# A change to a kernel

A Trainium2 kernel in raw Bass. Each change is traced through the code before it is run; then its result is given, and at the end why.

## The inputs

From the reference program:

~~~python
D_MODEL = 1024
BATCH = 1
SEQ = 256
DEPTH = 1
DEC_BATCH = 1
DEC_SEQ = 2048
PAST_LEN = 256
GRID_W = 64
N_HEADS_A = 8
HEAD_DIM = 64
W_A = N_HEADS_A * HEAD_DIM
W_B = 512
CONV_K = 31
CONV_PAD = CONV_K // 2
WIN_R_MAX = 8
WIN_C = 16
EPS = 1e-6
PROJ_SPLITS = (W_A, 2 * W_A, 3 * W_A, 4 * W_A, 4 * W_A + 2 * W_B, 4 * W_A + 3 * W_B)
D_IN = 4 * W_A + 3 * W_B + 2 * D_MODEL
kernel_name = "gated_natten_conformer_prefix_diffusion"
_drawn_inputs = setup_inputs
def setup_inputs(seed: int = 0) -> dict:
    key = jax.random.key(seed)
    ks = jax.random.split(key, 20)
    n = jax.random.normal
    f32 = jnp.float32
    return {
        "x_prompt": n(ks[0], (BATCH, SEQ, D_MODEL), f32),
        "x_sample": n(ks[1], (DEC_BATCH, DEC_SEQ, D_MODEL), f32),
        "cache_k": n(ks[2], (DEC_BATCH, DEPTH, PAST_LEN, N_HEADS_A, HEAD_DIM), f32),
        "cache_v": n(ks[3], (DEC_BATCH, DEPTH, PAST_LEN, N_HEADS_A, HEAD_DIM), f32),
        "c": n(ks[4], (DEC_BATCH, D_MODEL), f32),
        "c_ctx": n(ks[5], (D_MODEL,), f32),
        "rms_g": 1.0 + 0.1 * n(ks[6], (DEPTH, D_MODEL), f32),
        "w_ada": 0.5 * D_MODEL ** -0.5 * n(ks[7], (DEPTH, D_MODEL, 3 * D_MODEL), f32),
        "b_ada": 0.01 * n(ks[8], (DEPTH, 3 * D_MODEL), f32),
        "w_in": D_MODEL ** -0.5 * n(ks[9], (DEPTH, D_MODEL, D_IN), f32),
        "b_in": 0.01 * n(ks[10], (DEPTH, D_IN), f32),
        "rel_bias": 0.1 * n(ks[11], (DEPTH, N_HEADS_A, 2 * WIN_R_MAX - 1, 2 * WIN_C - 1), f32),
        "dw_w": CONV_K ** -0.5 * n(ks[12], (DEPTH, CONV_K, W_B), f32),
        "dw_b": 0.01 * n(ks[13], (DEPTH, W_B), f32),
        "ln_g": 1.0 + 0.1 * n(ks[14], (DEPTH, W_B), f32),
        "ln_b": 0.01 * n(ks[15], (DEPTH, W_B), f32),
        "w_proj_a": W_A ** -0.5 * n(ks[16], (DEPTH, W_A, D_MODEL), f32),
        "w_proj_b": W_B ** -0.5 * n(ks[17], (DEPTH, W_B, D_MODEL), f32),
        "w_out": D_MODEL ** -0.5 * n(ks[18], (DEPTH, D_MODEL, D_MODEL), f32),
        "final_g": 1.0 + 0.1 * n(ks[19], (D_MODEL,), f32),
    }
def setup_inputs(seed=0):
    import zlib
    import numpy as np
    out = dict(_drawn_inputs(seed))
    spreads = {}
    factors = {'cache_k': 8.0,
     'cache_v': 7.398,
     'b_ada': 4.474,
     'b_in': 6.309,
     'rel_bias': 64.0,
     'dw_b': 8.0,
     'ln_g': 7.644,
     'ln_b': 64.0}
    for name, (base, spread) in spreads.items():
        noise = np.random.default_rng([zlib.crc32(name.encode()), seed]).standard_normal(out[name].shape)
        drawn = base * np.exp(spread * noise) if base else spread * noise
        out[name] = __import__('jax').numpy.asarray(drawn.astype(out[name].dtype))
    for name, factor in factors.items():
        out[name] = (out[name] * factor).astype(out[name].dtype)
    return out
~~~

## The kernel

This version passes the check below. Parts that the changes do not touch are left out, as marked.

~~~python
from contextlib import ExitStack
import numpy as np
import concourse.bass as bass
from concourse import mybir
F32 = mybir.dt.float32
F32R = mybir.dt.float32r
BF16 = mybir.dt.bfloat16
ALU = mybir.AluOpType
ACT = mybir.ActivationFunctionType
AX_X = mybir.AxisListType.X
ds = bass.ds
P = 128
D = 1024
KC = D // P
LAT, CTX = 2048, 256
TOK = LAT + CTX
HEADS, DH = 8, 64
WA = WB = 512
TAPS, PAD = 31, 15
# ... lines 20 to 28 left out
R_BIN, R_DWB, R_LNG, R_LNB, R_RMS, R_BADA, R_C = 0, 44, 48, 52, 56, 64, 88
# ... lines 30 to 59 left out
PAIRS = FIRST + SECOND
# ... lines 61 to 93 left out
    for n, (kind, _) in enumerate(blocks):
        units.append((kind, n))
        before = blocks[n - 1][0] if n else ""
# ... lines 97 to 101 left out
BLOCKS, CUNITS = context_list()
# ... lines 103 to 108 left out
CU_BANK = [(0, 2, 1, 3)[i % 4] for i in range(len(CUNITS))]
SLOT_OF_BLOCK = [(0, 5, 6, 1, 2, 3, 4)[n % 7] for n in range(36)] + [5, 6, 1, 2, 0, 4, 3, 5]
# ... lines 111 to 158 left out
def front_plan():
# ... lines 160 to 165 left out
    for _, u, s in uses:
# ... lines 167 to 212 left out
    p.half, p.before, p.done, p.on_act, p.on_dve, p.full_at = {}, {}, {}, {}, {}, {}
# ... lines 214 to 235 left out
def modulation(nc, io, cst, hT_hi, hT_lo):
# ... lines 237 to 239 left out
    io.q_rows = nc.dram_tensor("q_rows", (HEADS, 2, DH, TOK), F32, kind="Internal").ap()
    io.k_hi, io.k_lo = (nc.dram_tensor(f"k_{h}_rows", (WA, KW), F32, kind="Internal").ap() for h in ("hi", "lo"))
    io.z_rows = nc.dram_tensor("z_rows", (HEADS, 2, DH, TOK // 2), F32, kind="Internal").ap()
# ... lines 243 to 245 left out
    sem = lambda n: ctx.enter_context(nc.semaphore(n))
# ... lines 247 to 249 left out
    WB_AT = [7 * OP, 7 * OP + 28672]
    RAW_AT = WB_AT[1] + 28672
    OUT_AT = RAW_AT + 8192
# ... lines 253 to 262 left out
    x_first = put("x_first", [P, 4, D], WB_AT[0])
# ... lines 264 to 290 left out
    silu_c, ssum, tmp, rstd = small("silu_c", [P, 2 * KC]), small("ssum", [P, 18]), small("rms_tmp", [P, 4]), small("rstd", [P, 18])
# ... lines 292 to 294 left out
    scale1, bias1 = put("scale1", [P, KC, 2], OUT_AT + 1024), put("scale_bias1", [P, KC], OUT_AT + 1024 + 64)
    taps = put("tap_rows", [P, P], OUT_AT + 1536)
    ada_row = put("ada_row", [P, 2, 512], OUT_AT + 2048)
    silu_wide, fold = put("silu_wide", [P, KC, 32], OUT_AT + 6144), put("fold_rows", [P, 2], OUT_AT + 7168)
    table_pad = put("table_pad", [HEADS, BT], U_AT)
    wada = [put(f"w_ada{i}", [P, 2, KC, 256], OP * o) for i, o in enumerate((4, 5, 6, 4))]
    wgate = put("w_gate", [P, KC, 256], HI_AT)
    gacc, grow = put("gate_acc", [P, 2, 256], HI_AT + 8192), put("gate_row", [1, 2, 256], HI_AT + 10240)
    gbias = put("gate_bias", [1, D], HI_AT + 12288)
# ... lines 304 to 310 stand in the diff
    start_in, rows_in = sem("start_in"), sem("rows_in")
    x_sem = {(c, f): sem(f"x_in{c}_{f}") for c, f in ((0, 0), (0, 2), (1, 0), (1, 2), (4, 0))}
    dve_set, tab_move = sem("constants_set"), sem("bias_table_moved")
    ada_in, gate_in, gb_in = [sem(f"weights_in{i}") for i in range(8)], sem("gate_in"), sem("gate_bias_in")
    cols_done, ada_out, ada_mm, ada_sum = sem("columns_done"), sem("rows_out"), sem("ada_turned"), sem("ada_sum")
    sq_done, rms_done, xn_done = sem("sq_done"), sem("rms_done"), sem("xn_done")
    tr_done, hf_done, hi_done, lo_done = sem("tr_done"), sem("hf_done"), sem("h_hi_done"), sem("h_lo_done")
# ... lines 318 to 327 left out
    x_in = {(c, f): (x_sem[c % 2, f], 32) if c in (2, 3) else (x_sem[c, f], 16) for c, f, _ in RMS}
# ... lines 329 to 333 left out
    def bias_of(kind, col):
        if kind == "q":
            return cst.qbias[:, col // P:col // P + 1]
        return cst.cols[:, col // P:col // P + 1]
    def scale_of(kind):
        return -DH ** -0.5 if kind == "q" else 1.0
# ... lines 340 to 351 left out
    def x_tile(c, t):
        if c == 0:
            return x_first[:, t]
        if c == 4:
            return x_ctx[:, t]
        return x_tiles[(4 if c == 3 else 2) + t // 2][:, t % 2]
# ... lines 358 to 363 left out
            return hc_hi[:, k], hc_lo[:, k]
        if c % 2 == 0:
            return a_hi[k // H][:, k % H], a_lo[k // H][:, k % H]
        if k >= H:
            return a_hi[6][:, k - H], a_lo[6][:, k - H]
        return a21_hi[:, k], a21_lo[:, k]
# ... lines 370 to 382 stand in the diff
    def wait_c_free(eng, q, part):
        if q == LAST_B and part in ("C21", "C22"):
            wait_hi_read(eng, pl.last_hi[c_slot(q, part)])
            return
        back = 2 if part == "C12" else 1
# ... lines 388 to 424 left out
        h, before = cx.half[i, role], cx.before[i, role]
# ... lines 426 to 449 left out
    for j, q0 in enumerate(GLU_AT):
        quota = (1, 4, 2) if j >= 4 else (2, 6, 2) if j == 2 else (2, 5, 2)
        left, q, pos = TAPS, q0 + 1, 2 if j else 3
        stop = (GLU_AT[j + 1] + 1, 1) if j % 4 < 3 else (NQ1 - 1, 0) if j < 4 else (LAST_B, 2)
        while left:
# ... lines 455 to 458 left out
            tap_plan[q, pos] = tap_plan.get((q, pos), []) + [(j, TAPS - left + i) for i in range(n)]
# ... lines 460 to 470 left out
    for q, (kind, _, _) in enumerate(PAIRS):
# ... lines 472 to 485 left out
    def load_block(sp, n):
        s, before = SLOT_OF_BLOCK[n], SLOT_BEFORE[n]
# ... lines 488 to 491 left out
        elif s == 3:
            sp.wait_ge(tr_done, F_TR + 24)
# ... lines 494 to 503 left out
    def load_x(sp, c, first):
        at = CHUNKS[c][0] + P * first
        src = (io.x_prompt if c == 4 else io.x_sample[at:at + 2 * P]).rearrange("(t p) d -> p t d", p=P)
        dst = x_first[:, first:first + 2] if c == 0 else x_ctx[:] if c == 4 else x_tiles[(4 if c == 3 else 2) + first // 2][:]
        sp.dma_start(dst, src).then_inc(x_in[c, first][0], 16)
    def store_part(sp, q, part):
        kind, cols = cols_of(q)
# ... lines 511 to 513 left out
        col, c = cols[b], chunks_of(q)[e]
# ... lines 515 to 517 left out
        if kind == "z" or kind == "g":
# ... lines 519 to 522 left out
            if kind == "z" and col < ZA0 + WA:
                head = (col - ZA0) // DH
                for i in range(2):
                    sp.dma_start(io.z_rows[head + i, c % 2, :, 512 * (c // 2):512 * (c // 2) + 512],
                                 stg[DH * i:DH * i + DH, s]).then_inc(out_d[s], 16)
# ... lines 528 to 536 left out
        for i, (done, count, slot) in enumerate(((outs, pl.out_at[q, part], h), (lk, pl.hk_at[q, part], s))):
            sp.wait_ge(done, count)
            if kind == "q":
                head = (col - Q0) // DH
                for j in range(2):
                    sp.dma_start(io.q_rows[head + j, i, :, tok], stg_r[DH * j:DH * j + DH, slot].bitcast(F32)).then_inc(out_d[slot], 16)
# ... lines 543 to 556 left out
    def load_u_ctx(sp, j):
        b = j - 4
        if b:
            sp.wait_ge(tap_done, TAPS * j)
# ... lines 561 to 566 left out
    def store_unit(sp, i):
# ... lines 568 to 573 left out
        if kind in ("q", "k", "ck"):
            for j, r in enumerate(("hi", "lo")):
                h = half[r]
                if kind == "q":
                    head = (col - Q0) // DH
                    for e in range(2):
                        sp.dma_start(io.q_rows[head + e, j, :, LAT:TOK], xo_r[DH * e:DH * e + DH, h].bitcast(F32)).then_inc(xo_d[h], 16)
# ... lines 581 to 585 left out
        tiles = xo[:, h].rearrange("p (t d) -> p t d", t=2)
        if kind == "sk":
            sp.dma_start(io.state_k[:, col - K0:col - K0 + P].rearrange("(t p) d -> p t d", p=P), tiles).then_inc(xo_d[h], 16)
        elif kind == "sv":
            for dst in (io.v[LAT:TOK, col - V0:col - V0 + P], io.state_v[:, col - V0:col - V0 + P]):
                sp.dma_start(dst.rearrange("(t p) d -> p t d", p=P), tiles).then_inc(xo_d[h], 16)
        elif kind == "val":
            sp.dma_start(io.u_ctx[col - GA0:col - GA0 + P], xo[:, h]).then_inc(xo_d[h], 16)
        elif kind == "z" and col < ZA0 + WA:
            head = (col - ZA0) // DH
            for e in range(2):
                for t in range(2):
                    sp.dma_start(io.z_rows[head + e, t, :, LAT // 2:TOK // 2], xo[DH * e:DH * e + DH, h, P * t:P * t + P]
# ... lines 599 to 601 left out
    def front_sync(sp, load_first):
        def load_ada(i):
            if i == 3:
                sp.wait_ge(ada_sum, 1)
            for h in range(2):
                col = h * D + 256 * i
                sp.dma_start(wada[i][:, h], io.w_ada[:, col:col + 256].rearrange("(c p) n -> p c n", p=P)
                             ).then_inc(ada_in[i], 16)
# ... lines 610 to 621 left out
            col = 2 * D + 256 * g
            sp.dma_start(wgate[:], io.w_ada[:, col:col + 256].rearrange("(c p) n -> p c n", p=P)).then_inc(gate_in, 16)
        def store_gate(g):
            sp.wait_ge(grow_done, g + 1)
            sp.dma_start(io.gate[:, 256 * g:256 * g + 256].unsqueeze(0), grow[:]).then_inc(grow_out, 16)
        for r, a in ((0, io.c_ctx), (KC, io.c)):
# ... lines 628 to 635 stand in the diff
        load_ada(2)
        load_first_w(2)
        load_ada(3)
        load_x(sp, 1, 0)
        load_x(sp, 1, 2)
        sp.wait_ge(dve_set, 2)
# ... lines 642 to 747 left out
    def stored_kinds(sp, kinds, za):
        for s in range(8):
            counts = [0]
            for q, (kind, c1, _) in enumerate(PAIRS):
# ... lines 752 to 763 left out
    def front_pool(pool):
        pool.memset(half[:], -0.5).then_inc(rms_done, 1)
        pool.wait_ge(rms_done, 1)
        def inverse_root(j):
# ... lines 768 to 770 left out
            if j:
                pool.wait_ge(rms_done, 2 * j + 1)
            pool.tensor_scalar(tmp[:, 0:w], ssum[:, t], 1.0 / D, EPS, ALU.mult, ALU.add).then_inc(rms_done, 1)
            pool.wait_ge(rms_done, 2 * j + 2)
            pool.tensor_tensor(rstd[:, t], tmp[:, 0:w], half[:, 0:w], ALU.pow).then_inc(rms_done, 1)
# ... lines 776 to 813 left out
    def weight_sum(eng, q, n):
# ... lines 815 to 817 left out
        if n == 1:
            eng.wait_ge(w_in, w_in_at[q])
            if q == 0:
                eng.wait_ge(bw_lod, 4)
                eng.wait_ge(tr_done, F_TR + KC)
# ... lines 823 to 849 left out
    def front_act(act, first_exponents):
        for r, a, n in ((R_BIN, io.b_in, 44), (R_DWB, io.dw_b, 4), (R_LNG, io.ln_g, 4), (R_LNB, io.ln_b, 4),
                        (R_RMS, io.rms_g, 8), (R_BADA, io.b_ada, 24)):
            act.dma_start(rows[r:r + n, :], a.rearrange("(r p) -> r p", p=P)).then_inc(rows_in, 16)
        act.dma_start(taps[0:4 * TAPS, :], io.dw_w.rearrange("k (b p) -> (k b) p", p=P)).then_inc(rows_in, 16)
        act.wait_ge(tr_done, 1)
        act.activation(silu_c[:], ps_c, ACT.Silu).then_inc(ada_out, 1)
        act.wait_ge(dve_set, 1)
        act.activation(silu_wide[:, :, 0:2], ps_c.rearrange("p (g k) -> p k g", g=2), ACT.Silu).then_inc(ada_out, 1)
        sq = [0]
        def row_of(i):
            act.wait_ge(ada_sum, i + 1)
            if i >= 2:
                act.wait_ge(ada_mm, i - 1)
            act.activation(ada_row[:, i % 2], ps_sum[i % 2], ACT.Copy).then_inc(ada_out, 1)
        def squares(c, t):
# ... lines 866 to 869 left out
            act.activation(square[:], x_tile(c, t), ACT.Square, accum_out=ssum[:, 4 * c + t:4 * c + t + 1]).then_inc(sq_done, 1)
            sq[0] += 1
        def first_high(n):
            act.wait_ge(bw_in[n % 2], 16 * (n // 2 + 1))
            act.activation(fw_hi[n][:], fw_raw[n % 2][:], ACT.Copy).then_inc(bw_hid, 1)
        def modulate(s):
            c, k = STEPS[s]
            w, g = CHUNKS[c][1], 0 if c == 4 else 1
            if s < KC and s % 2 == 0:
                act.wait_ge(cols_done, 4 + 3 * (s // 2) + 3)
            act.wait_ge(tr_done, F_TR + s + (2 if c == 4 and s % 2 == 0 else 1))
            act.activation(h_f32(c, k), turn_place(s)[:, 0:w], ACT.Identity,
                           bias=cst.shift[:, k, g:g + 1], scale=cst.scale[:, k, g:g + 1]).then_inc(hf_done, 1)
        def evict_unit(u):
# ... lines 884 to 887 left out
            act.activation(stg[:, u % 5], banks[:, u % 4], ACT.Sigmoid, bias=bias_of("g", G0 + P * n)).then_inc(one_out, 1)
        def high(q, group):
            a, e = W_GROUPS[group]
            b, scale = buf(q), scale_of(PAIRS[q][0])
# ... lines 892 to 896 left out
            if q == 0:
                act.wait_ge(tr_done, F_TR + KC)
# ... lines 899 to 912 left out
            act.activation(w_hi[b][:, a:e], src, ACT.Copy, scale=scale).then_inc(w_hid, 1)
        def s_high(g, i, half_of=None):
# ... lines 915 to 919 left out
            act.activation(a_hi[op][:, part], s_raw[op][:, part], ACT.Copy).then_inc(s_hid, 2 if half_of is None else 1)
        def first_part(q):
            kind, cols = cols_of(q)
            wait_c_free(act, q, "C11")
            act.wait_ge(mm, MM_AT["P1", q])
            act.activation(part_ap(q, "C11"), result_ap(q, banks[:, q % 2]), ACT.Identity, bias=bias_of(kind, cols[0])).then_inc(copied, 1)
        def second_part(q):
            kind, cols = cols_of(q)
            wait_c_free(act, q, "C12")
            act.wait_ge(mm, MM_AT["P6", q])
            act.activation(part_ap(q, "C12"), result_ap(q, banks[:, q % 2]), ACT.Identity, bias=bias_of(kind, cols[1]), scale=-1.0).then_inc(copied, 1)
        def third_part(q):
            kind, cols = cols_of(q)
            wait_c_free(act, q, "C22")
            act.wait_ge(mm, MM_AT["P7", q])
            act.activation(part_ap(q, "C22"), result_ap(q, banks[:, q % 2]), ACT.Identity, bias=bias_of(kind, cols[1]), scale=-1.0).then_inc(copied, 1)
        def fourth_part(q):
            kind, cols = cols_of(q)
            wait_c_free(act, q, "C21")
            act.wait_ge(mm, MM_AT["P4", q])
            act.activation(part_ap(q, "C21"), result_ap(q, banks[:, q % 2]), func_of(kind), bias=bias_of(kind, cols[0])).then_inc(copied, 1)
            if kind in ("q", "k"):
                key_high(q, "C21")
        def key_high(q, part):
            wait_hi_free(act, q, part)
            wait_summed(act, q, part)
            act.activation(stg_r[:, pl.hi_slot[q, part]], slot_ap(q, part), ACT.Copy).then_inc(outs, 1)
        def finish_part(q, part):
            kind, cols = cols_of(q)
# ... lines 949 to 960 left out
        def value_copy(q, part):
# ... lines 962 to 965 left out
            act.activation(stg[:, pl.hi_slot[q, part]], Z, ACT.Copy).then_inc(outs, 1)
        def conv_copy(j):
            w = C1W if j < 4 else C2W
            act.wait_ge(tap_done, TAPS * (j + 1))
# ... lines 970 to 973 left out
            act.activation(acc_sb[:, 0:w], ps_acc[:, 0:w], ACT.Copy).then_inc(conv_c, 1)
        def block_high(n):
            s = SLOT_OF_BLOCK[n]
            act.wait_ge(bw_in[s], 16 * cw_count[n] + (32 if s < 2 else 0))
            act.activation(cw_hi[s][:], cw_raw[s][:], ACT.Copy, scale=scale_of(BLOCKS[n][0])).then_inc(bw_hid, 1)
        def evict_context(i):
# ... lines 980 to 983 left out
            src = banks[:, CU_BANK[i], 0:CTX]
# ... lines 985 to 991 left out
            if kind in ("sk", "ck", "sv"):
                op = act.activation(dst, src, ACT.Copy)
            else:
                op = act.activation(dst, src, func_of(kind), bias=bias_of(kind, col))
            op.then_inc(one_out, 1)
        squares(0, 0)
# ... lines 998 to 1005 stand in the diff
        first_high(1)
        modulate(2)
        modulate(3)
        first_high(2)
        row_of(2)
        modulate(4)
        modulate(5)
        row_of(3)
# ... lines 1014 to 1137 left out
        finish_part(b, "C12")
        fourth_part(a)
        fourth_part(b)
    def front_dve(dve, first_softens):
        dve.memset(silu_wide[:], 0.0).then_inc(dve_set, 1)
        dve.memset(table_pad[:], 0.0).then_inc(dve_set, 1)
# ... lines 1144 to 1156 stand in the diff
            for t in tiles:
                x = x_tile(c, first + t)
                dve.tensor_scalar(x, x, rstd[:, 4 * c + first + t:4 * c + first + t + 1], None, ALU.mult).then_inc(xn_done, 1)
        def first_low(n):
            dve.wait_ge(bw_hid, n + 1)
            dve.tensor_tensor(fw_lo[n][:], fw_raw[n % 2][:], fw_hi[n][:].bitcast(F32), ALU.subtract).then_inc(bw_lod, 1)
        def coefficients(i):
            dve.wait_ge(ada_mm, i + 1)
            if i == 0:
                dve.wait_ge(cols_done, 4)
            k = slice(2 * i, 2 * i + 2)
            wide = lambda a: a.unsqueeze(2).to_broadcast([P, 2, 2])
            dve.tensor_tensor(scale1[:, k], ps_ada[i % 2][:, 1], wide(bias1[:, k]), ALU.add
                              ).then_inc(cols_done, 1)
            dve.tensor_tensor(cst.shift[:, k], ps_ada[i % 2][:, 0],
                              wide(cst.cols[:, R_BADA + 2 * i:R_BADA + 2 * i + 2]), ALU.add).then_inc(cols_done, 1)
            dve.wait_ge(cols_done, 4 + 3 * i + 1)
            dve.tensor_tensor(cst.scale[:, k], scale1[:, k], wide(cst.cols[:, R_RMS + 2 * i:R_RMS + 2 * i + 2]),
                              ALU.mult).then_inc(cols_done, 1)
# ... lines 1176 to 1187 left out
        def low(q, group):
            a, e = W_GROUPS[group]
            b, scale = buf(q), scale_of(PAIRS[q][0])
            dve.wait_ge(w_hid, 4 * q + group + 1)
            if group in (0, 3):
                if q == 0:
                    dve.wait_ge(bw_lod, 4)
                    dve.wait_ge(tr_done, F_TR + KC)
# ... lines 1196 to 1206 left out
            dve.scalar_tensor_tensor(w_lo[b][:, a:e], src, scale, w_hi[b][:, a:e].bitcast(F32), ALU.mult, ALU.subtract
                                     ).then_inc(w_lod, 1)
        def operand_sum(g, name, part_of=None):
            part = slice(0, H) if part_of is None else slice(2 * part_of, 2 * part_of + 2)
            if name == "S1":
                dve.wait_ge(hf_done, 16 if g == 0 else 38 + 2 * part_of)
                dve.wait_ge(tr_done, F_TR + (16 if g == 0 else 40 if part_of else 38))
# ... lines 1214 to 1221 left out
            else:
                dve.wait_ge(s_sum, 8 * g + 2 * S_AT["S2"])
                op = dve.tensor_tensor(s_raw[5][:, part], hf[3][:, part], s_raw[2][:, part], ALU.add)
# ... lines 1225 to 1233 left out
        def sum_11(q):
            dve.wait_ge(mm, MM_AT["P2", q])
            dve.wait_ge(copied, ACT_AT["s1", q])
            dve.tensor_tensor(part_ap(q, "C11"), result_ap(q, Z), part_ap(q, "C11"), ALU.add).then_inc(summed, 1)
        def sum_12(q):
            dve.wait_ge(mm, MM_AT["Q3", q])
            dve.wait_ge(copied, ACT_AT["s2", q])
            dve.tensor_tensor(part_ap(q, "C12"), result_ap(q, banks[:, 2 + q % 2]), part_ap(q, "C12"), ALU.add).then_inc(summed, 1)
        def sum_22(q):
            dve.wait_ge(mm, MM_AT["Q5", q])
            dve.wait_ge(copied, ACT_AT["s3", q])
            dve.tensor_tensor(part_ap(q, "C22"), result_ap(q, banks[:, 2 + q % 2]), part_ap(q, "C22"), ALU.add).then_inc(summed, 1)
        def glu_second(q):
# ... lines 1247 to 1251 left out
            if j:
                dve.wait_ge(tap_done, TAPS * j)
            dve.tensor_tensor(u_buf[:, at:at + 512], slot_ap(q, "C22"), slot_ap(q, "C21"), ALU.mult).then_inc(u_done, 1)
# ... lines 1255 to 1260 left out
        def glu_first(q):
# ... lines 1262 to 1265 left out
            dve.tensor_tensor(u_buf[:, at:at + 512], slot_ap(q, "C12"), glu_gate[:], ALU.mult).then_inc(u_done, 1)
        def tap(j, k):
            w, b = C1W if j < 4 else C2W, j % 4
            src, dst = u_buf[:, k:k + w], ps_acc[:, 0:w]
            by = cst.taps[:, 4 * k + b:4 * k + b + 1]
            if k == 0:
# ... lines 1272 to 1276 left out
                op = dve.tensor_scalar(dst, src, by, cst.cols[:, R_DWB + b:R_DWB + b + 1], ALU.mult, ALU.add)
            else:
                dve.wait_ge(tap_done, TAPS * j + k)
                op = dve.scalar_tensor_tensor(dst, src, by, dst, ALU.mult, ALU.add)
# ... lines 1281 to 1284 left out
        def gate_products(g):
# ... lines 1286 to 1288 left out
            for kc in range(KC):
                for e in range(2):
                    by = silu_c[:, e * KC + kc:e * KC + kc + 1]
                    if kc == 0:
                        op = dve.tensor_scalar(gacc[:, e], wgate[:, kc], by, None, ALU.mult)
                    else:
                        dve.wait_ge(gchain, 16 * g + 2 * (kc - 1) + e + 1)
                        op = dve.scalar_tensor_tensor(gacc[:, e], wgate[:, kc], by, gacc[:, e], ALU.mult, ALU.add)
                    op.then_inc(gchain, 1)
        def gate_bias(g):
# ... lines 1299 to 1302 left out
            dve.tensor_tensor(grow[:], ps_gate[0:1].rearrange("p (e n) -> p e n", e=2),
                              gbias[:, 256 * g:256 * g + 256].unsqueeze(1).to_broadcast([1, 2, 256]), ALU.add).then_inc(grow_done, 1)
        def block_low(n):
            s, scale = SLOT_OF_BLOCK[n], scale_of(BLOCKS[n][0])
            dve.wait_ge(bw_hid, F_W + n + 1)
            dve.scalar_tensor_tensor(cw_lo[s][:], cw_raw[s][:], scale, cw_hi[s][:].bitcast(F32), ALU.mult, ALU.subtract
                                     ).then_inc(bw_lod, 1)
        def evict_context(i):
# ... lines 1311 to 1314 left out
            src = banks[:, CU_BANK[i], 0:CTX]
            if kind == "val":
# ... lines 1317 to 1319 left out
                dve.scalar_tensor_tensor(xo[:, cx.half[i, "out"]], src, bias_of(kind, col),
                                         xo[:, cx.half[CU_AT["gate", n - 1], "sig"]], ALU.add, ALU.mult).then_inc(one_dve, 1)
                return
            wait_half_free(dve, i, "lo")
            dve.wait_ge(one_out, cx.on_act[i])
            hi, lo = xo_r[:, cx.half[i, "hi"]].bitcast(F32), xo_r[:, cx.half[i, "lo"]]
            if kind == "ck":
                op = dve.tensor_tensor(lo, src, hi, ALU.subtract)
            else:
# ... lines 1329 to 1341 stand in the diff
        coefficients(2)
        split(4)
        split(5)
        coefficients(3)
        split(6)
        normalize(2)
        split(7)
        normalize(3)
# ... lines 1350 to 1406 left out
        normalize(4)
# ... lines 1408 to 1421 left out
        for i, (kind, n) in enumerate(CUNITS):
            if BLOCK_UNIT[n] == i:
                if 1 <= n and n + 2 < NB:
                    block_low(n + 2)
                if 4 <= n < 8:
                    normalize(5 + (n - 4) // 2, ((n - 4) % 2,))
                if 12 <= n < 16:
                    normalize(7 + (n - 12) // 2, ((n - 12) % 2,))
# ... lines 1430 to 1462 left out
    def front_pe(pe, first_scores):
        pe.wait_ge(start_in, 48)
        pe.transpose(ps_c, c_rows[:], cst.ident[0:2 * KC, 0:2 * KC]).then_inc(tr_done, 1)
        pe.wait_ge(ada_out, 2)
        pe.wait_ge(dve_set, 4)
        def ada_products(i):
            pe.wait_ge(ada_in[i], 32)
            if i >= 2:
                pe.wait_ge(cols_done, 4 + 3 * (i - 1))
            for r in range(KC // 4):
                for g in range(4):
                    last = pe.matmul(ps_sum[i % 2][32 * g:32 * g + 32], silu_wide[:, 4 * r + g], wada[i][:, :, 4 * r + g],
                                     start=(r == 0), stop=(r == KC // 4 - 1))
            last.then_inc(ada_sum, 1)
        def turn_row(i):
            pe.wait_ge(ada_out, 2 + i + 1)
            for h in range(2):
                for m in range(2):
# ... lines 1481 to 1487 stand in the diff
                pe.wait_ge(xn_done, tiles_before[c])
            if turn_before(s) is not None:
                pe.wait_ge(hf_done, turn_before(s) + 1)
            elif s == 16:
                pe.wait_ge(grow_done, 4)
                pe.wait_ge(hf_done, 16)
            elif s == 24:
                pe.wait_ge(summed, SUM_AT["c11", NQ1 - 1])
                pe.wait_ge(hf_done, 24)
            for t in range(CHUNKS[c][1] // P):
                tr = pe.transpose(turn_place(s)[:, P * t:P * t + P], x_tile(c, t)[:, P * k:P * k + P], cst.ident[:])
            tr.then_inc(tr_done, 1)
        def unit_products(u, k):
            n, c = UNITS[u]
            hi, lo = h_pair(c, k)
            out = banks[:, u % 4]
# ... lines 1504 to 1508 left out
        def step(i, which):
            pe.wait_ge(lo_done, i + 1)
            for u in which:
                if i < KC:
                    pe.wait_ge(bw_lod, UNITS[u][0] + 1)
# ... lines 1514 to 1537 stand in the diff
        step(0, [2])
        step(1, [2])
        turn_row(2)
        step(2, [2])
        step(3, [2])
        ada_products(3)
        turn(7)
        step(4, [0, 1, 2])
        turn_row(3)
        step(5, [0, 1, 2])
        step(6, [0, 1, 2])
        step(7, [0, 1])
        s = KC
        for i, upto in enumerate(TURNED_BY):
            while s < upto:
                turn(s)
                s += 1
            if i == 0:
                step(KC - 1, [2])
            else:
                step(KC - 1 + i, [3, 4, 5])
# ... lines 1559 to 1563 left out
        def product(name, q, start):
            a, b = OP_AT[FACTORS[name][0]], W_AT[FACTORS[name][1]]
            w = buf(q)
            out = banks[:, {"P1": q % 2, "P6": q % 2, "P7": q % 2, "P4": q % 2, "Q5": 2 + q % 2, "Q3": 2 + q % 2, "P2": 4}[name]]
# ... lines 1568 to 1620 left out
        def turn_values(q, part):
# ... lines 1622 to 1631 left out
            for t in range(4):
                tr = pe.transpose(Z[:, P * t:P * t + P], stg[:, c_slot(q, part), P * t:P * t + P], cst.ident[:])
            tr.then_inc(vt, 1)
# ... lines 1635 to 1665 left out
        turn(16)
        turn(17)
        q3(q - 1)
        turn(18)
        turn(19)
        q5(q)
        turn(20)
        turn(21)
        p7(q)
        turn(22)
        turn(23)
        p4(q)
        q3(q)
        def context_products(i):
            kind, n = CUNITS[i]
            s = SLOT_OF_BLOCK[n]
            out = banks[:, CU_BANK[i], 0:CTX]
# ... lines 1683 to 1690 left out
        def context_turns(i):
# ... lines 1692 to 1699 left out
            for t in range(2):
# ... lines 1701 to 1705 left out
                tr = pe.transpose(banks[:, CU_BANK[i], P * t:P * t + P], src, cst.ident[:])
            tr.then_inc(mm, 1)
# ... lines 1708 to 1753 left out
BANDS = [(0, 12, 0), (4, 16, 1), (12, 16, 1), (20, 12, 2)]
SETS = [(0, 24, 0), (8, 32, 1), (24, 32, 1), (40, 24, 2)]
# ... lines 1756 to 1786 left out
def attend(nc, io, cst):
    ctx = io.stack
    sem = lambda n: ctx.enter_context(nc.semaphore(n))
# ... lines 1790 to 1825 left out
    banks = io.banks
# ... lines 1827 to 1831 left out
    col_done, tab_done = sem("cols_done"), sem("tables_done")
    s_mm, red, exp_done = sem("scores_mm"), sem("minima"), sem("exp_done")
    tr_done, pt_dve, pt_act, pv_done, z_scaled = (sem("probs_turned"), sem("pt_dve"), sem("pt_act"), sem("pv_done"),
                                                  sem("z_scaled"))
    inv_done, wide_done, y_done, y_out = sem("inv_done"), sem("inv_spread"), sem("y_done"), [sem("y_out0"), sem("y_out1")]
    PAIRS = [(8 * e + b, 8 * e + 4 + b) for e in range(2) for b in range(4)] + [(LT, LT + 1)]
# ... lines 1838 to 1840 left out
    def keys_of(buf, n, i):
        if i >= LT:
            return None, buf[n % 2][:, LAT:TOK]
        kr0, nr, _ = BANDS[i // 4]
        kc0, w, _ = SETS[i % 4]
# ... lines 1846 to 1885 left out
    def store_y(sp, n, part):
        sp.wait_ge(y_done, PPH * n + Y_PARTS[part][1])
        for half in range(2):
            rows, tok, at = y_rows(n, half, part)
            sp.dma_start(io.ya[rows, tok], y_sb[DH * half:DH * half + DH, n % 2, at]).then_inc(y_out[n % 2], 16)
# ... lines 1891 to 1912 left out
    def _(sp):
# ... lines 1914 to 1949 left out
        def load_masks(q, rows, cols):
            q.dma_start(rows[:], io.row_mask.rearrange("t p r -> p t r")).then_inc(mask_in, 16)
            q.dma_start(cols[:], io.col_mask.rearrange("t p r -> p t r")).then_inc(mask_in, 16)
# ... lines 1953 to 1989 left out
    def _(pe):
# ... lines 1991 to 2007 left out
        def turn_probs(m):
# ... lines 2009 to 2021 left out
            if nb:
                win = half_of(0)
                for j in range(nb - 1):
                    tr = pe.transpose(win[0:w4, j], p_sb[:, m % 2, w4 * j:w4 * j + w4], cst.ident[:])
                tr.then_inc(tr_done, 1)
# ... lines 2027 to 2029 left out
            for j in range(2):
                tr = pe.transpose(rest[:, 1 + j], p_sb[:, m % 2, nk + P * j:nk + P * j + P], cst.ident[:])
            tr.then_inc(tr_done, 1 if nb else 2)
# ... lines 2033 to 2075 left out
    def _(dve):
# ... lines 2077 to 2091 left out
        def copy_window(m):
# ... lines 2093 to 2096 left out
            dve.wait_ge(tr_done, 2 * m + 1)
# ... lines 2098 to 2107 left out
        def gate_out(k):
# ... lines 2109 to 2124 left out
            dve.tensor_tensor(scaled, i_t, z, ALU.mult).then_inc(z_scaled, 1)
            dve.wait_ge(z_scaled, k + 1)
            dve.tensor_tensor(y, o, scaled, ALU.mult).then_inc(y_done, 1)
# ... lines 2128 to 2143 left out
    def _(act):
        def exponents(m):
# ... lines 2146 to 2150 left out
            if m >= 2:
                act.wait_ge(tr_done, 2 * (m - 1))
# ... lines 2153 to 2157 left out
        def copy_rest(m):
            n, i = BODY[m]
            nb, w4 = key_blocks(i)
            act.wait_ge(tr_done, 2 * m + 2)
# ... lines 2162 to 2164 left out
            act.activation(pT[:, m % 4, 3 + first:6], ps_t[TURN_BANK[m, 1]][:, first:3], ACT.Copy).then_inc(pt_act, 1)
        def spread(k):
# ... lines 2167 to 2169 left out
            act.activation(inv_wide[:, k % 2], inv[:, k % 2].unsqueeze(2).to_broadcast([P, 2, DH]), ACT.Copy).then_inc(wide_done, 1)
# ... lines 2171 to 2189 left out
    def _(pool):
# ... lines 2191 to 2195 left out
        def bias_tables(n):
# ... lines 2197 to 2205 left out
            cols, wide, by_row, by_col = (win_c, window, rmask, cmask) if n else (win_c_0, window_0, rmask_0, cmask_0)
# ... lines 2207 to 2245 left out
PARTS = {"C11": (0, 0, "P2"), "C22": (1, 1, "P7"), "C12": (0, 1, "P3"), "C21": (1, 0, "P4")}
# ... lines 2247 to 2267 left out
def tail(nc, io, cst):
    T = Tail()
    ctx = io.stack
    sem = lambda n: ctx.enter_context(nc.semaphore(n))
# ... lines 2272 to 2285 left out
    for c, (_, w) in enumerate(MC):
# ... lines 2287 to 2292 left out
    var_eps, rstd, shift = (at(n, [P, 2, 1], stats + 96 + 32 * i) for i, n in enumerate(("ln_var", "ln_rstd", "ln_shift")))
# ... lines 2294 to 2304 left out
    banks = io.banks
# ... lines 2306 to 2426 left out
    def tail_sync(sp):
        load_zb_pair(sp, 1)
        for og in range(40):
            c, o = divmod(og, 8)
            s = 2 * o + 1
            if c:
                for i, (lt, _, _) in enumerate(turns(c)):
                    if i >= 2:
                        _, a, b = turns(c)[i - 2]
# ... lines 2436 to 2514 left out
    def turn_in(pe, lt):
# ... lines 2516 to 2526 left out
        for b in range(4):
            src = cv_pair[lt // 2][:, b, P * (lt % 2):P * (lt % 2) + P] if lt < EARLY else cv[:, lt % 2, b]
            tr = pe.transpose(ln_bank(lt, False)[:, P * b:P * b + P], src, cst.ident[:])
        tr.then_inc(t_in, 1)
    def turn_back(pe, lt):
# ... lines 2532 to 2536 left out
        for b in range(4):
            src = normed0[:, P * b:P * b + P] if lt < EARLY else normed[:, lt % 2, P * b:P * b + P]
            tr = pe.transpose(ln_bank(lt, True)[:, P * b:P * b + P], src, cst.ident[:])
        tr.then_inc(t_back, 1)
# ... lines 2541 to 2615 left out
        for out, cols in pieces:
# ... lines 2617 to 2622 left out
    def norm(act, lt):
# ... lines 2624 to 2629 left out
        act.activation(dst, ln_bank(lt, False), ACT.Identity, bias=shift[:, lt % 2], scale=rstd[:, lt % 2]).then_inc(n_done, 1)
    def back(act, lt, blocks=range(4)):
# ... lines 2632 to 2634 left out
        for b in blocks:
            src = ln_bank(lt, True)[:, P * b:P * b + P]
            dst = cv_pair[lt // 2][:, b, P * (lt % 2):P * (lt % 2) + P] if lt < EARLY else act_sb[:, lt % 2, b]
            op = act.activation(dst, src, ACT.Identity if lt < EARLY else ACT.Silu, bias=cst.cols[:, R_LNB + b:R_LNB + b + 1],
                                scale=cst.cols[:, R_LNG + b:R_LNG + b + 1])
# ... lines 2640 to 2655 left out
    def yb_high(act, lt):
        src, c, tok = yb_parts(lt)
        if lt == 0:
            act.wait_ge(first_done, 1)
            act.activation(y_hi[c][:, 4:6, tok], src[:, 0:2], ACT.Copy).then_inc(first_hid, 1)
        b = 2 if lt == 0 else 0
        act.wait_ge(yb_done, yb_count(lt))
        act.activation(y_hi[c][:, 4 + b:8, tok], src[:, b:4], ACT.Copy).then_inc(yb_hid, 1)
    def ya_high(act, c, j):
        act.wait_ge(rows_in[c], 16)
        act.activation(y_hi[c][:, 2 * j:2 * j + 2], y_raw[c][:, 2 * j:2 * j + 2], ACT.Copy).then_inc(ya_hid, 1)
    def wp_high(act, o):
        act.wait_ge(weights_in[o], 32 + (32 if o < 4 else 0))
        act.activation(wp_hi[:, o], wp_raw[:, o], ACT.Copy).then_inc(wp_hid, 1)
    def wo_high(act, p):
# ... lines 2671 to 2674 left out
        act.activation(wo_hi[h][:, k], wo_raw[h][:, k], ACT.Copy).then_inc(wo_hid, 1)
    def block_high(act, n):
# ... lines 2677 to 2680 left out
        act.activation(bhi[n], t_raw[n], ACT.Copy).then_inc(wo_hid, 1)
# ... lines 2682 to 2689 left out
    def token_high(act, n, e):
# ... lines 2691 to 2697 left out
        act.activation(t_hi[n][:], src, ACT.Copy).then_inc(tok_hid, 1)
    def copy_first(act, e):
        act.wait_ge(mm2, OM_AT["P1", e])
        act.wait_ge(z_done, Z_AT["C11", e - 1] if e else 3)
        act.activation(c11_at, sums_at[e % 2], ACT.Copy).then_inc(copied, 1)
    def copy_fifth(act, e):
# ... lines 2704 to 2706 left out
        act.activation(s1t1[:], s1t1_at, ACT.Copy).then_inc(copied, 1)
    def copy_second(act, e):
        act.wait_ge(mm2, OM_AT["P6", e])
        act.wait_ge(z_done, Z_AT["C12", e - 1] if e else 5)
        act.activation(c12_at, sums_at[e % 2], ACT.Copy).then_inc(copied, 1)
    def copy_last(act, e):
        act.wait_ge(summed, sums(e, 1))
        act.wait_ge(z_done, NU)
        act.activation(last_at[:, 0:256], sums_at[e % 2][:, 256:512], ACT.Copy).then_inc(copied, 1)
    def square_of(act, at, p, cols, into):
        act.wait_ge(z_done, at)
        act.wait_ge(sq_done, at - 1)
        act.activation(square[:, 0:cols.stop - cols.start], x_t[p % XR][:, cols], ACT.Square, scale=D ** -0.5, accum_out=into).then_inc(sq_done, 1)
# ... lines 2720 to 2722 left out
    def square_part(act, part, e):
        t, h, _ = PARTS[part]
# ... lines 2725 to 2729 left out
    def tail_act(act):
        for n, (c, o, branch) in enumerate(M_UNITS):
# ... lines 2732 to 2739 left out
            if c == 4 and branch:
                act.wait_ge(m_done, 32 + o + 1)
                act.activation(mo_hi[:, :, o], m_raw[:, o % MR].rearrange("p (t n) -> p t n", n=P), ACT.Copy).then_inc(m_hid, 1)
# ... lines 2743 to 2803 left out
        act.activation(x, x, ACT.Copy, scale=rs[:, p:p + 1]).then_inc(half_done, 1)
# ... lines 2805 to 2811 left out
    def shift_of(dve, lt):
# ... lines 2813 to 2815 left out
        dve.scalar_tensor_tensor(shift[:, lt % 2], mv[:, lt % 2, 0:1], -1.0, rstd[:, lt % 2], ALU.mult, ALU.mult).then_inc(sh_done, 1)
    def gate_yb(dve, lt):
        src, c, tok = yb_parts(lt)
        if lt < EARLY:
            dve.wait_ge(zb0_in[lt // 2 % 2], 16 * (lt // 4 + 1))
            z = zb_pair[lt // 2][:]
            if lt == 0:
                dve.wait_ge(first_act, 1)
                dve.tensor_tensor(src[:, 0:2], src[:, 0:2], z[:, 0:2], ALU.mult).then_inc(first_done, 1)
# ... lines 2825 to 2830 left out
        dve.tensor_tensor(src, src, z, ALU.mult).then_inc(yb_done, 1)
# ... lines 2832 to 2874 left out
    def token_sum(pool, n, e):
# ... lines 2876 to 2881 left out
        pool.tensor_tensor(s_raw[n][:], a, b, ALU.add if n == "S1" else ALU.subtract).then_inc(pool_sum, 1)
    def tail_dve(dve):
# ... lines 2884 to 2922 left out
        def final_last(p):
            x, fg2 = x_t[p % XR], fg[:, 0:512]
            dve.wait_ge(r_done, 2 * p + 3)
            dve.scalar_tensor_tensor(x[:, 0:512], x[:, 0:512], rs[:, p:p + 1], fg2, ALU.mult, ALU.mult).then_inc(fin_done, 1)
        def final(p):
            dve.wait_ge(r_done, 2 * p + 2)
            dve.scalar_tensor_tensor(x_t[p % XR][:], x_t[p % XR][:], rs[:, p:p + 1], fg[:], ALU.mult, ALU.mult).then_inc(fin_done, 1)
# ... lines 2930 to 3121 left out
    cst = Arrays()
    with ExitStack() as ctx:
        sb = lambda n, s, d=F32: ctx.enter_context(nc.sbuf_tensor(n, s, d))
        cst.ident = sb("ident", [P, P])
        cst.cols = sb("param_cols", [P, R_C])
        cst.taps = sb("taps", [P, 4 * TAPS])
        cst.qbias = sb("q_bias", [P, 4])
        cst.shift, cst.scale = sb("shift", [P, KC, 2]), sb("scale", [P, KC, 2])
        cst.gate = sb("gate_rows_2", [2, D])
# ... lines 3131 to 3166 left out
~~~

## The check

Each version is built for the chip and then run in the instruction-level simulator with its race detector on. The run must end, and the outputs must be finite and agree with the reference within bounds. A version can fail by a data race, a semaphore race, a deadlock, NaN or inf, wrong values, a read of memory that it has not written, or a refusal by the build. The simulator fills memory that was never written with NaN and refuses most reads of bytes that still belong to an earlier tile.

## Change 1, to the kernel above

~~~diff
--- before.py
+++ after.py
@@ -304,7 +304,7 @@
     io.banks = banks = ctx.enter_context(nc.psum_tensor("banks", [P, 8, 512], F32))
     Z = banks[:, 4]
     ps_acc = banks[:, 5:8].rearrange("p a n -> p (a n)")
-    ps_rows, ps_taps, ps_c = banks[:, 5, 0:R_C], banks[:, 6, 0:4 * TAPS], banks[:, 7, 0:2 * KC]
+    ps_rows, ps_taps, ps_c = banks[:, 0, 0:R_C], banks[:, 1, 0:4 * TAPS], banks[:, 7, 0:2 * KC]
     ps_sum = [banks[:, 3], banks[:, 4]]
     ps_ada = [a.rearrange("p (h m g) -> p h m g", m=2, g=2) for a in (banks[:, 3, 0:8], banks[:, 4, 0:8])]
     ps_gate = banks[:, 7]
@@ -370,13 +370,13 @@
     def turn_place(s):
         c, k = STEPS[s]
         if c < 2:
-            return banks[:, 5 + s % 3]
+            return banks[:, 2 if s == 3 else 5 + (s if s < 3 else s - 4) % 3]
         if c == 4:
             return banks[:, 7, CTX * (k % 2):CTX * (k % 2) + CTX]
         return banks[:, 4 + 3 * (s % 2)]
     def turn_before(s):
         if s < 16:
-            return s - 3 if s >= 3 else None
+            return None if s < 4 else s - 3 if s >= 7 else s - 4
         if s < 24:
             return s - 1 if s >= 18 and s % 2 == 0 else None
         return s - 2 if s >= 26 else None
@@ -628,8 +628,8 @@
             sp.dma_start(c_rows[r:r + KC, :], a.rearrange("(r p) -> r p", p=P)).then_inc(start_in, 16)
         sp.dma_start(cst.ident[:], io.ident).then_inc(start_in, 16)
         load_x(sp, 0, 0)
+        load_ada(0)
         load_x(sp, 0, 2)
-        load_ada(0)
         load_first_w(0)
         load_ada(1)
         load_first_w(1)
@@ -998,8 +998,9 @@
         squares(0, 1)
         squares(0, 2)
         squares(0, 3)
-        row_of(0)
         first_high(0)
+        act.wait_ge(rms_done, 5)
+        act.activation(x_first[:, 3], x_first[:, 3], ACT.Copy, scale=rstd[:, 3:4]).then_inc(xn_done, 1)
         modulate(0)
         modulate(1)
         row_of(1)
@@ -1144,13 +1145,17 @@
         dve.memset(ones[:], 1.0).then_inc(dve_set, 1)
         dve.wait_ge(start_in, 48)
         dve.tensor_reduce(fold[:], cst.ident[:].rearrange("p (g c) -> p c g", g=4)[:, 0:2], AX_X, ALU.add).then_inc(dve_set, 1)
-        dve.wait_ge(tr_done, 2)
-        dve.tensor_copy(cst.cols[:, 0:R_C], ps_rows).then_inc(cols_done, 1)
-        dve.wait_ge(tr_done, 3)
-        dve.tensor_copy(cst.taps[:], ps_taps).then_inc(cols_done, 1)
-        dve.wait_ge(cols_done, 2)
-        dve.tensor_scalar(cst.qbias[:], cst.cols[:, 0:4], -DH ** -0.5, None, ALU.mult).then_inc(cols_done, 1)
-        dve.tensor_scalar(bias1[:], cst.cols[:, R_BADA + KC:R_BADA + 2 * KC], 1.0, None, ALU.add).then_inc(cols_done, 1)
+        def columns():
+            dve.wait_ge(tr_done, 2)
+            dve.tensor_copy(cst.cols[:, 0:R_C], ps_rows).then_inc(cols_done, 1)
+            dve.wait_ge(tr_done, 3)
+            dve.tensor_copy(cst.taps[:], ps_taps).then_inc(cols_done, 1)
+            dve.wait_ge(cols_done, 2)
+            dve.tensor_scalar(cst.qbias[:], cst.cols[:, 0:4], -DH ** -0.5, None, ALU.mult).then_inc(cols_done, 1)
+            dve.tensor_scalar(bias1[:], cst.cols[:, R_BADA + KC:R_BADA + 2 * KC], 1.0, None, ALU.add).then_inc(cols_done, 1)
+        def first_row():
+            dve.wait_ge(ada_sum, 1)
+            dve.tensor_copy(ada_row[:, 0], ps_sum[0]).then_inc(ada_out, 1)
         def normalize(j, tiles=(0, 1)):
             c, first, n = RMS[j]
             dve.wait_ge(rms_done, 2 * j + 3)
@@ -1329,13 +1334,15 @@
                 op = dve.scalar_tensor_tensor(lo, src, bias_of(kind, col), hi, ALU.add, ALU.subtract)
             op.then_inc(one_dve, 1)
         normalize(0)
-        normalize(1)
+        columns()
+        first_row()
         coefficients(0)
+        normalize(1, (0,))
         first_low(0)
         split(0)
         split(1)
+        coefficients(1)
         first_low(1)
-        coefficients(1)
         split(2)
         split(3)
         first_low(2)
@@ -1481,7 +1488,12 @@
                     at = 256 * h + P * m
                     last = pe.matmul(ps_ada[i % 2][:, h, m], ada_row[:, i % 2, at:at + P], fold[:], start=True, stop=True)
             last.then_inc(ada_mm, 1)
-        tiles_before = {0: 4, 1: 8, 4: 10, 2: 14, 3: 18}
+        tiles_before = {1: 8, 4: 10, 2: 14, 3: 18}
+        def first_turn(s, tiles):
+            pe.wait_ge(xn_done, tiles[-1] + 1)
+            for t in tiles:
+                tr = pe.transpose(turn_place(s)[:, P * t:P * t + P], x_tile(0, t)[:, P * s:P * s + P], cst.ident[:])
+            return tr
         def turn(s):
             c, k = STEPS[s]
             if k == 0:
@@ -1514,24 +1526,30 @@
                 elif i == KC and u >= 4:
                     pe.wait_ge(one_out, u - 3)
                 unit_products(u, i % KC)
+        def keep_busy(n):
+            for _ in range(n):
+                pe.transpose(banks[:, 4, 0:P], cst.ident[:], cst.ident[:])
+        keep_busy(20)
+        for s in range(4):
+            first_turn(s, (0, 1))
         pe.wait_ge(rows_in, 16 * 7)
         pe.transpose(ps_rows, rows[0:R_C, :], cst.ident[0:R_C, 0:R_C]).then_inc(tr_done, 1)
         pe.transpose(ps_taps, taps[0:4 * TAPS, :], cst.ident[0:4 * TAPS, 0:4 * TAPS]).then_inc(tr_done, 1)
-        pe.wait_ge(cols_done, 2)
-        for s in range(3):
-            turn(s)
         ada_products(0)
         turn_row(0)
+        keep_busy(8)
+        for s in range(4):
+            first_turn(s, (2, 3)).then_inc(tr_done, 1)
+        turn(4)
+        pe.wait_ge(cols_done, 2)
+        step(0, [0])
         ada_products(1)
-        step(0, [0])
         step(1, [0])
         turn_row(1)
-        turn(3)
-        turn(4)
+        turn(5)
         step(0, [1])
         step(1, [1])
         step(2, [0, 1])
-        turn(5)
         step(3, [0, 1])
         turn(6)
         ada_products(2)
~~~

### Trace

1. Hunks in the diff's order.
- `ps_rows` and `ps_taps` move from banks 5 and 6 to banks 0 and 1.
- `turn_place` puts s=0,1,2 in banks 5,6,7, s=3 in bank 2, and s=4.. in `5 + (s-4)%3`. `turn_before` follows it.
- `load_ada(0)` is issued before `load_x(sp, 0, 2)`.
- ScalarE loses `row_of(0)` and gains a wait `rms_done` 5 plus an in-place scale of `x_first[:, 3]` that increments `xn_done`.
- VectorE: the column copies become `columns()`, and `first_row()` copies `ps_sum[0]` to `ada_row[:, 0]` with an `ada_out` increment.
- VectorE order becomes normalize(0), columns, first_row, coefficients(0), normalize(1,(0,)); `coefficients(1)` moves before `first_low(1)`.
- TensorE: `tiles_before` loses key 0, and `first_turn` is added.
- TensorE: `keep_busy` writes bank 4, and the front sequence is reordered.

2. Banks 0 and 1. The transposes into `ps_rows` and `ps_taps` raise `tr_done` to 2 and 3, and `columns()` waits for those same values. The first product into bank 0 is `step(0, [0])`, behind `pe.wait_ge(cols_done, 2)`, and both copies are done by then. Bank 1 is written later still, by `step(0, [1])`. While VectorE reads bank 0, TensorE writes banks 1 and 3. No collision.

3. Turn banks. s=4 goes to bank 5 with before=0, s=5 to 6 with 1, s=6 to 7 with 2, s=7 to 5 with 4, s=8 to 6 with 5, and s=15 to 5+11%3=7 with 12. Slot 12 is 5+8%3=7, so that matches. s=3 sits alone in bank 2, whose next writer is `step(0, [2])`. Before it, `step(3, ...)` waits `lo_done` 4. The low half of step 3 comes after its f32 value from modulate(3), so the bank has been read. Bank 7 also holds `ps_c`; `pe.wait_ge(ada_out, 2)` orders both Silu reads before `first_turn(2, ...)`.

4. `keep_busy`. It reads `cst.ident`, which is landed by `start_in` 48, and writes bank 4 columns 0:128. Nobody reads that output. The first 20 precede everything in bank 4. The next 8 follow `turn_row(0)`, while VectorE reads bank 3 in coefficients(0). `ada_products(1)` writes bank 4 later on the same engine, with start set. MATMULs complete in program order, as the TensorE page says, so this is clean.

5. `ada_out` now has two incrementing engines. ScalarE gives 1 and 2, VectorE's first_row gives 3, and ScalarE's row_of(1) gives 4. Could first_row help meet the wait for 2? It waits `ada_sum` 1, which TensorE raises only after its own `ada_out` 2 wait. Could row_of(1) meet the wait for 3? It needs `ada_sum` 2, from `ada_products(1)`, which is after `turn_row(0)`. Both are ordered. Row slot 0 is rewritten by row_of(2) behind `ada_mm` 1, so that is ordered too.

6. `xn_done` also has two incrementing engines. VectorE increments it in normalize(0), tile 0 and then tile 1, behind `rms_done` 3. ScalarE increments it for tile 3 behind `act.wait_ge(rms_done, 5)`. TensorE's `first_turn(s, (0, 1))` waits `tiles[-1] + 1` = 2 and reads x_first tiles 0 and 1. Is the tile 3 increment ordered after tile 1's, or after this wait?

7. Trace of the ScalarE side: four squares, `first_high(0)` (wait `bw_in`), then `rms_done` 5. On the pool, the memset gives 1, root 0 gives 2 and 3, and root 1 waits 3 and gives 4 and 5. The printed pool lines wait on `rms_done` only. Lines 768 to 770 are left out; they would be where the squares are awaited. No printed line in this chain waits on `xn_done` or on VectorE's normalize(0). VectorE may still be in its memsets or its reduce when root 1 finishes. Count then: VectorE tile 0 gives 1, ScalarE tile 3 gives 2, and the wait for 2 passes with tile 1 still being scaled. TensorE would transpose `x_first[:, 1]` during VectorE's write. In the opposite order, tiles 0 and 1 meet the wait properly. So different increments can meet one wait, whatever the usual timing. The slow `load_x(sp, 0, 2)`, now behind `load_ada(0)`, and `first_high(0)` make the bad order unlikely in time but do not exclude it.

8. The second wait, `first_turn(s, (2, 3))` at 4, needs tiles 0, 1, 2 and 3. The next VectorE increment is normalize(2), far behind split(0), which depends on modulate(0). That follows ScalarE's tile 3 in its queue and TensorE's turned tiles. Only the four can meet it.

9. Scale in place. `x_first[:, 3]` was read by squares(0,3) on ScalarE. `rstd[:, 3:4]` comes from root 1, whose `rms_done` reaches 5. The scale operand is a [P,1] column in SBUF, which is legal for ScalarE. VectorE no longer touches tile 3, because tiles is (0,).

10. Deadlock walk. TensorE: first turns need normalize(0), then rows, taps, ada_products(0), and turn_row(0) needs first_row. VectorE runs columns (needs `tr_done` 3), first_row (`ada_sum` 1), coefficients(0) (`ada_mm` 1), then tile 2. TensorE finishes tiles 2 and 3, and `turn(4)` waits `hf_done` 1. ScalarE's modulate(0) waits `cols_done` 7 and `tr_done` F_TR+1, both reached. `step(0, [0])` waits for split(0) and first_low(0), which are served before `coefficients(1)`. TensorE then issues `ada_products(1)`, ScalarE's row_of(1) follows modulate(1), and turn_row(1) gives `ada_mm` 2. `turn(5)` needs `hf_done` 2. No cycle.

11. `load_ada(0)` writes `wada[0]` at OP*4, and `x_first` lies at 7*OP. Swapping two queue entries leaves each on its own semaphore, so nothing new overlaps.

12. Weighing. Banks, `ada_out` and progress hold. The fault is the shared `xn_done`: the wait for 2 can be met by tile 0 plus ScalarE's tile 3 as well as by tiles 0 and 1. A race detector should report that at the first turns as a semaphore race, with the data race on `x_first[:, 1]` as its consequence. Doubt remains over the left-out pool lines. The forecast is a semaphore race.

Verdict before the run: it fails with a semaphore race (chance of passing: 12 in 100).

### Result

The version failed with a semaphore race.

~~~text
SemaphoreRace: Activation (I-17584) increments semaphore 125:xn_done from 2 to 3 and is not ordered after PE (I-2015)'s wait for it >= 2, which can be met by DVE (I-13267) (incremented it to 1), DVE (I-13268) (incremented it to 2) and also by DVE (I-13267) (incremented it to 1) and this update: on hardware the wait may pass after either.
~~~

## Trying a fix

Steps 6 and 7 found this. I-17584 is ScalarE's scaling of tile 3, I-2015 the wait for `xn_done` 2 in `first_turn`, I-13267 and I-13268 are `normalize(0)`. ScalarE's increment must follow both; a wait for 2 before it supplies that.

~~~diff
--- before.py
+++ after.py
@@ -1001,4 +1001,5 @@
         first_high(0)
         act.wait_ge(rms_done, 5)
+        act.wait_ge(xn_done, 2)
         act.activation(x_first[:, 3], x_first[:, 3], ACT.Copy, scale=rstd[:, 3:4]).then_inc(xn_done, 1)
         modulate(0)
~~~

ScalarE's increment now follows the two that the first turns count. VectorE's third increment follows its own first two in order, so the new wait is safe as well. `normalize(0)` needs only squares that ScalarE issued earlier, so no cycle arises. The wait for 4 still needs all four tiles. What remains is a second fault that the first one hid, in the reordered banks or in omitted lines. Chance of passing: 83 in 100.

The patched version passed the check.

The pass confirms that ScalarE's update no longer stands in for tile 1; the patched version was not run on a chip. The patch cures the fault and gives up only scaling tile 3 before tiles 0 and 1. A separate semaphore for tile 3 would also do if the kernel had one to spare, with later counts lowered. The forecast's "needs only squares" is too narrow: `dve.wait_ge(start_in, 48)` also precedes `normalize(0)`, and that its root waits for squares is a guess at left-out pool lines.

## Why change 1 failed

The deciding rule can be read from the message and the repair together: an increment that a wait did not count is safe when it is ordered after that wait, or after the increments that the wait counted. ScalarE's had neither order.

A chip could meet this fault (not run). The architecture page says that engines synchronize only through semaphores. In the bad order TensorE could transpose tile 1 unscaled or during VectorE's write. The exposure depends on timing. In the passing kernel every printed `xn_done` increment was on VectorE, and the first turns waited for 4, from `tiles_before`.

The trace in hindsight. Steps 6 and 7 decided it, and they hold. Step 7 rested partly on the pool lines left out; the result settles that they give no order that prevents this. The data race on `x_first[:, 1]` was named there as a consequence of the same fault, and the check reports none in the patched version. The patched version also supports steps 3, 5 and 10 on banks, `ada_out` and progress, for the simulator only.

To carry over. When a change moves one of several counted updates to a second engine, and a consumer then waits for a partial count, list every set of increments that can reach that count. Check that the new engine's increment cannot stand in for one the consumer needs.
